# A change to a kernel

A Trainium2 kernel in raw Bass. Each change is traced through the code before it is run; then its result is given, and at the end why.

## The inputs

From the reference program:

~~~python
D_MODEL = 1024
BATCH = 1
SEQ = 128
DEPTH = 1
DEC_BATCH = 1
DEC_SEQ = 512
PAST_LEN = 256
GRID_W = 64
ATT_WIDTH = D_MODEL // 2
CONV_WIDTH = D_MODEL - ATT_WIDTH
HEAD_DIM = 64
N_ATT_HEADS = ATT_WIDTH // HEAD_DIM
CONV_K = 3
WIN_ROWS_MAX = 8
WIN_COLS = 16
COL_BLOCK = 16
KEY_SPAN = COL_BLOCK + WIN_COLS
N_COL_BLOCKS = GRID_W // COL_BLOCK
CTX_Q_BLOCK = 128
N_GROUPS = 4
EXPERTS_PER_GROUP = 4
N_EXPERTS = N_GROUPS * EXPERTS_PER_GROUP
TOP_K = 2
D_EXPERT = D_MODEL // 4
ALPHA = (2 * DEPTH) ** 0.25
BETA = (8 * DEPTH) ** -0.25
LN_EPS = 1e-5
NEG_INF = -1e30
kernel_name = "hybrid_natten_shortconv_hmoe_diffusion_step"
_drawn_inputs = setup_inputs
def setup_inputs(seed: int = 0) -> dict:
    key = jax.random.key(seed)
    ks = jax.random.split(key, 22)
    D = D_MODEL
    mix = ATT_WIDTH + CONV_WIDTH
    def nrm(k, shape, s):
        return s * jax.random.normal(k, shape, jnp.float32)
    return {
        "x_prompt": nrm(ks[0], (BATCH, SEQ, D), 1.0),
        "x_sample": nrm(ks[1], (DEC_BATCH, DEC_SEQ, D), 1.0),
        "cache_k": nrm(ks[2], (DEC_BATCH, DEPTH, N_ATT_HEADS, PAST_LEN, HEAD_DIM), 1.0),
        "cache_v": nrm(ks[3], (DEC_BATCH, DEPTH, N_ATT_HEADS, PAST_LEN, HEAD_DIM), 1.0),
        "c": nrm(ks[4], (DEC_BATCH, D), 1.0),
        "c_ctx": nrm(ks[5], (D,), 1.0),
        "w_ada": nrm(ks[6], (DEPTH, D, 6 * D), 0.5 * D ** -0.5),
        "b_ada": nrm(ks[7], (DEPTH, 6 * D), 0.02),
        "w_in": nrm(ks[8], (DEPTH, D, 3 * ATT_WIDTH + 3 * CONV_WIDTH), D ** -0.5),
        "conv_w": nrm(ks[9], (DEPTH, CONV_K, CONV_WIDTH), CONV_K ** -0.5),
        "rpb": nrm(ks[10], (DEPTH, N_ATT_HEADS, 2 * WIN_ROWS_MAX - 1, 2 * WIN_COLS - 1), 0.1),
        "w_out": nrm(ks[11], (DEPTH, mix, D), BETA * mix ** -0.5),
        "ln1_g": 1.0 + nrm(ks[12], (DEPTH, D), 0.02),
        "ln1_b": nrm(ks[13], (DEPTH, D), 0.02),
        "w_router_group": nrm(ks[14], (DEPTH, D, N_GROUPS), D ** -0.5),
        "b_router_group": nrm(ks[15], (DEPTH, N_GROUPS), 0.01),
        "w_router_expert": nrm(ks[16], (DEPTH, D, N_EXPERTS), D ** -0.5),
        "b_router_expert": nrm(ks[17], (DEPTH, N_EXPERTS), 0.01),
        "w_expert_in": nrm(ks[18], (DEPTH, N_EXPERTS, D, 2 * D_EXPERT), D ** -0.5),
        "w_expert_out": nrm(ks[19], (DEPTH, N_EXPERTS, D_EXPERT, D), BETA * D_EXPERT ** -0.5),
        "ln2_g": 1.0 + nrm(ks[20], (DEPTH, D), 0.02),
        "ln2_b": nrm(ks[21], (DEPTH, D), 0.02),
    }
def setup_inputs(seed=0):
    import zlib
    import numpy as np
    out = dict(_drawn_inputs(seed))
    spreads = {}
    factors = {'cache_k': 8.0,
     'cache_v': 6.845,
     'rpb': 64.0,
     'ln1_g': 2.789,
     'b_router_group': 159.06,
     'b_router_expert': 45.259,
     'ln2_g': 25.804,
     'ln2_b': 23.994,
     'ln1_b': 3.844}
    for name, (base, spread) in spreads.items():
        noise = np.random.default_rng([zlib.crc32(name.encode()), seed]).standard_normal(out[name].shape)
        drawn = base * np.exp(spread * noise) if base else spread * noise
        out[name] = __import__('jax').numpy.asarray(drawn.astype(out[name].dtype))
    for name, factor in factors.items():
        out[name] = (out[name] * factor).astype(out[name].dtype)
    return out
~~~

## The kernel

This version passes the check below. Parts that the changes do not touch are left out, as marked.

~~~python
import concourse.bass as bass
from concourse import mybir
from contextlib import ExitStack
def build(nc, ins, outs):
    fp32 = mybir.dt.float32
    fp32r = mybir.dt.float32r
    bf16 = mybir.dt.bfloat16
    i32 = mybir.dt.int32
    ALU = mybir.AluOpType
    ACT = mybir.ActivationFunctionType
    AX = mybir.AxisListType
    NS = ins["x_sample"].shape[1]
# ... lines 13 to 15 left out
    P = 128
    KD = D // P
    NT = TOK // P
    TS = NS // P
# ... lines 20 to 50 left out
    C_ID, C_TRI, C_MASK = 0, P, 2 * P
# ... lines 52 to 60 left out
    C_END = C_SEL + 2
    ctx = ExitStack()
    with ctx:
# ... lines 64 to 74 left out
        const = sb("const", [P, C_END])
# ... lines 76 to 86 left out
        PS = ctx.enter_context(nc.psum_tensor("PS", [P, 8, 512], fp32))
        ones = rows
        ident = const[:, C_ID:C_ID + P]
        back = const[:, C_BACK:C_BACK + P]
        tri = const[:, C_TRI:C_TRI + P]
        sel = const[:, C_SEL:C_SEL + 2]
        mask3 = const[:, C_MASK:C_MASK + 3 * SPAN].rearrange("p (a k) -> p a k", a=3)
# ... lines 94 to 105 left out
        x_nat = g1[:, :].rearrange("p (t d) -> p t d", t=NT)
        qT = g1[:, 0:HP * TOK].rearrange("p (m t) -> p m t", m=HP)
        kT = g1[:, HP * TOK:2 * HP * TOK].rearrange("p (m t) -> p m t", m=HP)
        x1 = x_nat
        x_strip = [x_nat[:, :, k * P:(k + 1) * P] for k in range(KD // 2)]
# ... lines 111 to 153 left out
        before = uni[:, 7984:7984 + 2 * NE].rearrange("p (b e) -> p b e", b=2)
        both = uni[:, 8016:8016 + 2 * NE].rearrange("p (b e) -> p b e", b=2)
# ... lines 156 to 223 left out
        s_xt = sem("x_transposed")
# ... lines 225 to 227 left out
        s_hp = sem("h_modulated_prompt")
# ... lines 229 to 353 left out
        def acc_read(eng, i):
            if i < 4:
                eng.wait_ge(s_acc_a, i + 1)
            elif i < 12:
                eng.wait_ge(s_acc_d, i - 3)
            else:
                eng.wait_ge(s_acc_a, i - 7)
        def w_used(eng, i):
            eng.wait_ge(s_acc, SUM0[i + 1])
        def overflow_chunks(eng):
            eng.wait_ge(s_over, 1)
            return eng.value_load(over_i[0:1, 0:1], min_val=0, max_val=MORE)
        def ada_bank(a):
            return (5, 6, 7, 4)[a]
        def sum_banks(i):
            return ((5, 6), (0, 1), (2, 3), (4, 7))[i] if i < 4 else (2 * (i % 2), 2 * (i % 2) + 1)
        T_ORDER = [NT - 1] + list(range(NT - 1))
        H2 = NT + 1
        def cond_of(t):
            return 1 if t == NT - 1 else 0
        OUT_BANK = [2 * ((n + 1) % 2) for n in range(NT)]
        def out_rows(t):
            return outs["y_prompt"][0] if t == NT - 1 else outs["y_sample"][0][t * P:(t + 1) * P, :]
        @block.sync
        def _(sp):
            sp.wait_ge(s_rpz, 1)
            sp.dma_start(rows[96:104, :], ins["c"][0].rearrange("(k c) -> k c", c=P)).then_inc(s_small, 16)
            sp.dma_start(rows[104:112, :], ins["c_ctx"].rearrange("(k c) -> k c", c=P)).then_inc(s_small, 16)
            sp.dma_start(rows[0:48, :], ins["b_ada"][0].rearrange("(s c) -> s c", c=P)).then_inc(s_small, 16)
            sp.dma_start(rows[64:76, :], ins["conv_w"][0].rearrange("k (m c) -> (k m) c", c=P)).then_inc(s_small, 16)
            def load_chunk(c, halves=(0, 1)):
                b, old = SLOT[c], LAST[c]
                for h in halves:
                    if old is not None and old[0] == "w":
                        sp.wait_ge(s_wlo, 2 * old[1] + h + 1)
                    elif old is not None and old[1] < NEAR:
                        sp.wait_ge(s_ada, 2 * old[1] + h + 1)
                    elif old is not None:
                        sp.wait_ge(s_adl, 2 * KD * (old[1] - NEAR) + KD * (h + 1))
                    sp.dma_start(raw_slot(b)[:, 4 * h:4 * h + 4, :], chunk_src(*c)[:, 4 * h:4 * h + 4, :]).then_inc(s_raw[b][h], 16)
            def mod_vector(dst, v, j):
                sp.dma_start(dst.rearrange("p (s c) -> p s c", s=KD),
                             dap(mod_dram, (v * KD * 2 + j) * P, [[0, P], [2 * P, KD], [1, P]])).then_inc(s_vec[j], 16)
            def load_third(a, h):
                sp.dma_start(raw_3[:, 4 * h:4 * h + 4, :], chunk_src("a", a)[:, 4 * h:4 * h + 4, :]).then_inc(s_raw3[h], 16)
            def load_x(h):
# ... lines 400 to 410 stand in the diff
                sp.wait_ge(s_ada, 3 + h)
                load_third(3, h)
            load_chunk(("w", 0), (1,))
            for c in STREAM[3:]:
                load_chunk(c)
            sp.wait_ge(s_wlo, 2 * (NW - 1))
            for b in range(2):
                sp.wait_ge(s_vout[b], 16 * (TS // 2))
            for n, step in ((0, 3), (1, 1)):
                for j in range(2):
                    for r in range(4):
                        src = dap(v_dram, ((4 * j + r) * GRID + KEY0[n]) * AW,
                                  [[AW, SPAN], [(KEY0[n + step] - KEY0[n]) * AW, 2], [1, AW]])
                        sp.dma_start(vblk[SPAN * r:SPAN * r + SPAN, 2 * n + j:2 * (n + step) + j + 1:2 * step, :],
                                     src).then_inc(s_vb, 16)
            sp.wait_ge(s_wlo, E0)
            sp.wait_ge(s_clo, 4)
            sp.wait_ge(s_mrd, 16)
            mod_vector(gate_a[1], 0, 1)
            mod_vector(lin_a[1], 2, 1)
            sp.dma_start(ln1_g, dap(ins["ln1_g"], 0, [[0, P], [1, D]])).then_inc(s_vec[1], 16)
            sp.dma_start(ln1_b, dap(ins["ln1_b"], 0, [[0, P], [1, D]])).then_inc(s_vec[1], 16)
            mod_vector(gate_a[0], 0, 0)
            mod_vector(lin_a[0], 2, 0)
            sp.wait_ge(s_yz, 32)
            sp.wait_ge(s_o, NV)
            sp.wait_ge(s_kps, 1)
            sp.dma_start(x1[:, NT - 1, :], ins["x_prompt"][0]).then_inc(s_xr[1], 16)
            mod_vector(lin_b[1], 1, 1)
            mod_vector(lin_b[0], 1, 0)
            sp.dma_start(x1[:, 0:TS, :], ins["x_sample"][0].rearrange("(t p) d -> p t d", p=P)).then_inc(s_xr[0], 16)
            def expert_in(e, h):
                slot = e % 2
                if h == 0 or e < 2:
                    sp.wait_ge(s_wlo, e + E0 - 1)
                else:
                    sp.wait_ge(s_wlp, e - 1)
                if e == 1:
                    sp.wait_ge(s_h2, 1 if h == 0 else H2)
                src = we_in[e].rearrange("(k p) n -> p k n" if e == 0 else "(p k) n -> p k n", p=P)
                sp.dma_start(raw_slot(slot)[:, 4 * h:4 * h + 4, :], src[:, 4 * h:4 * h + 4, :]).then_inc(s_raw[slot][h], 16)
            def expert_out(e):
                slot = e % 2
                if e < 2:
                    sp.wait_ge(s_h2, H2)
                    sp.wait_ge(s_h2t, NT)
# ... lines 457 to 504 left out
        def _(pool):
# ... lines 506 to 607 left out
                    nc.gpsimd.memset(small[:, 102:103], 0.0).then_inc(s_gi, 1)
            pool.wait_ge(s_pre, 16 * (NT - 1))
            for n, t in enumerate(T_ORDER[:-1]):
                pool.wait_ge(s_fin, n + 1)
                pool.dma_start(out_rows(t), fin_y[:, n, 1, :], accum_op=ALU.add).then_inc(s_done, 16)
        @block.scalar
        def _(act):
            act.dma_start(const[:, :], ins["const"]).then_inc(s_const, 16)
            act.wait_ge(s_small, 64)
            nc.scalar.activation(silu_t[96:112, :], rows[96:112, :], ACT.Exp, scale=-1.0).then_inc(s_silu, 1)
            def split_hi(i, halves=(0, 1)):
                if halves[0] == 0 and i >= 2:
                    w_used(act, i - 2)
                for h in halves:
                    raw_full(act, ("w", i), h)
                    half = slice(h * 4 * CH, (h + 1) * 4 * CH)
                    nc.scalar.activation(w_hi[:, i % 2, half], raw[:, SLOT["w", i], half], ACT.Copy).then_inc(s_whi, 1)
            def mod_copy(a):
                act.wait_ge(s_ada, 2 * a + 2)
                if a >= 2:
                    act.wait_ge(s_at0, a - 1)
                nc.scalar.activation(mod_row[:, a % 2, :], PS[:, ada_bank(a), :], ACT.Copy).then_inc(s_ar, 1)
            def modulate(k):
                act.wait_ge(s_mod, 1 + k // 4)
                if k >= 2:
                    act.wait_ge(s_hhi, k - 1)
                    act.wait_ge(s_hlo, k - 1)
                if k < 4:
                    act.wait_ge(s_xt, k + 1)
                    x_s, x_p = PS[:, k, :].rearrange("p (t c) -> p t c", t=TS), PS[:, 4, k * P:(k + 1) * P]
                else:
                    act.wait_ge(s_xc, k - 2)
                    x_s, x_p = x_strip[k - 4][:, 0:TS, :], x_strip[k - 4][:, TS, :]
                nc.scalar.activation(h_tmp[:, k % 2, 0:NS].rearrange("p (t c) -> p t c", t=TS), x_s, ACT.Identity,
                                     bias=modc[:, k, 0:1], scale=modc[:, 8 + k, 0:1]).then_inc(s_h, 1)
                nc.scalar.activation(h_tmp[:, k % 2, NS:TOK], x_p, ACT.Identity,
                                     bias=modc[:, k, 1:2], scale=modc[:, 8 + k, 1:2]).then_inc(s_hp, 1)
            def keep_x(g):
                act.wait_ge(s_xt, 5 + g)
                if g == 0:
                    nc.scalar.activation(x_nat[:, TS, 0:CH], PS[:, 7, :], ACT.Copy).then_inc(s_xc, 1)
                else:
                    nc.scalar.activation(x_strip[g - 1][:, 0:TS, :], PS[:, 3 - g % 2, :].rearrange("p (t c) -> p t c", t=TS),
                                         ACT.Copy).then_inc(s_xc, 1)
            split_hi(0, (0,))
            mod_copy(0)
# ... lines 654 to 668 stand in the diff
                               ap=[[NT * D, P], [-CB, r1 - r0], [P, NB], [-1, CB]])
            def evac(i):
                act.wait_ge(s_acc, i + 1)
                w = max(j for j in range(6) if SUM0[j] <= i)
                m = i - SUM0[w]
                b, b1 = sum_banks(i)
                if w == 0:
                    nc.scalar.activation(conv_y[:, m, 1:1 + HALF], PS[:, b, 0:HALF], ACT.Copy)
                    nc.scalar.activation(conv_y[:, m, 1 + HALF:1 + NS], PS[:, b1, 0:NS - HALF], ACT.Copy)
                    nc.scalar.activation(conv_y[:, m, 2 + NS:2 + TOK], PS[:, b1, NS - HALF:HALF], ACT.Copy).then_inc(s_acc_a, 1)
                elif w == 4:
                    r0 = HALF // GRID
                    nc.scalar.activation(q_back(m, 0, r0), PS[:, b, 0:HALF].rearrange("p (r n c) -> p r n c", n=NB, c=CB),
                                         ACT.Copy, scale=DH ** -0.5)
                    nc.scalar.activation(q_back(m, r0, ROWS), PS[:, b + 1, 0:NS - HALF].rearrange("p (r n c) -> p r n c", n=NB, c=CB),
                                         ACT.Copy, scale=DH ** -0.5)
                    nc.scalar.activation(qT[:, m, NS:TOK], PS[:, b + 1, NS - HALF:HALF], ACT.Copy,
                                         scale=DH ** -0.5).then_inc(s_acc_a, 1)
                elif w == 5:
                    nc.scalar.activation(kT[:, m, 0:HALF], PS[:, b, 0:HALF], ACT.Copy)
                    nc.scalar.activation(kT[:, m, HALF:TOK], PS[:, b + 1, 0:HALF], ACT.Copy).then_inc(s_acc_a, 1)
                else:
                    t = m
                    if t >= 2:
                        act.wait_ge(s_vout[t % 2], 16 * (t // 2))
                    else:
                        act.wait_ge(s_bd, 16)
                    nc.scalar.activation(stage[:, t % 2, :], PS[:, b, :], ACT.Copy).then_inc(s_acc_a, 1)
                    act.wait_ge(s_acc_a, i - 7)
                    if t < TS:
                        act.dma_start(v_dram[t * P:(t + 1) * P, :], stage[:, t % 2, :]).then_inc(s_vout[t % 2], 16)
                    else:
                        act.dma_start(outs["new_v"][0, 0].rearrange("h s d -> s h d"),
                                      stage[:, t % 2, :].rearrange("p (h d) -> p h d", h=HEADS)).then_inc(s_cache, 16)
            for w in range(6):
                first, end = SUM0[w], SUM0[w + 1]
                for m in range(end - first):
                    if w not in (1, 2):
                        evac(first + m)
                    if w == 5 and m == 0:
                        act.wait_ge(s_at0, NA)
                        nc.scalar.activation(late_row, PS[:, 6, 0:256], ACT.Copy).then_inc(s_ar, 1)
                    if w == 5 and m == 2:
                        act.wait_ge(s_mrow, 1)
                        nc.scalar.activation(cols[0:64, :], PS[0:64, 7, 0:P], ACT.Copy).then_inc(s_mrs, 1)
# ... lines 714 to 953 left out
        def _(dve):
# ... lines 955 to 960 left out
            link(V.memset(cond[:, :, :], 0.0))
            dve.wait_ge(s_silu, 1)
            link(V.tensor_scalar(silu_t[96:112, :], silu_t[96:112, :], 1.0, None, ALU.add))
            link(V.reciprocal(silu_t[96:112, :], silu_t[96:112, :]))
            V.tensor_tensor(rows[96:112, :], rows[96:112, :], silu_t[96:112, :], ALU.mult).then_inc(s_silu, 1)
            dve.wait_ge(s_rows, 1)
            V.tensor_copy(cols[:, :], PS[:, 7, 0:P]).then_inc(s_silu, 1)
            dve.wait_ge(s_silu, 3)
            V.tensor_copy(cond[:, :, 0:2], cols[:, 96:96 + 2 * KD].rearrange("p (j k) -> p k j", j=2)).then_inc(s_silu, 1)
            link(V.tensor_scalar(cols[:, 8:16], cols[:, 8:16], 1.0, None, ALU.add))
            def split_lo(i, halves=(0, 1)):
                for h in halves:
                    half = slice(h * 4 * CH, (h + 1) * 4 * CH)
                    dve.wait_ge(s_whi, 2 * i + h + 1)
                    V.tensor_tensor(w_lo[:, i % 2, half], raw[:, SLOT["w", i], half], w_hi[:, i % 2, half].bitcast(fp32),
                                    ALU.subtract).then_inc(s_wlo, 1)
            def mod_columns(u):
                dve.wait_ge(s_at0, 2 * u + 2)
                src = PS[:, 7, 0:32].rearrange("p (v u s j) -> p v u s j", v=2, u=2, s=4)
                dst = modc[:, 0:16, :].rearrange("p (v u s) j -> p v u s j", v=2, u=2)
                bias = cols[:, 0:16].rearrange("p (v u s) -> p v u s", v=2, u=2)
                V.tensor_tensor(dst[:, :, u], src[:, :, u], bias[:, :, u].unsqueeze(3).to_broadcast([P, 2, 4, 2]),
                                ALU.add).then_inc(s_mod, 1)
            def round_h(k):
                dve.wait_ge(s_h, k + 1)
                dve.wait_ge(s_hp, k + 1)
                V.tensor_copy(h_hi[:, k, :], h_tmp[:, k % 2, :]).then_inc(s_hhi, 1)
                dve.wait_ge(s_hhi, k + 1)
                V.tensor_tensor(h_lo[:, k, :], h_tmp[:, k % 2, :], h_hi[:, k, :].bitcast(fp32), ALU.subtract).then_inc(s_hlo, 1)
            def late_ada(a, h):
                b = a % 2
                dve.wait_ge(s_raw[1][h], 16 * NTH["a", a])
                if h == 0 and a >= NEAR + 2:
                    dve.wait_ge(s_at0, a - 1)
                for k in range(4 * h, 4 * h + 4):
                    for j in range(2):
                        acc, w = ada_sum[b][:, j, :], raw_slot(1)[:, k, :]
                        if k == 0:
                            V.tensor_scalar(acc, w, cond[:, k, j:j + 1], None, ALU.mult).then_inc(s_adl, 1)
                        else:
                            dve.wait_ge(s_adl, 2 * KD * (a - NEAR) + 2 * k + j - 1)
                            V.scalar_tensor_tensor(out=acc, in0=w, scalar=cond[:, k, j:j + 1], in1=acc,
                                                   op0=ALU.mult, op1=ALU.add).then_inc(s_adl, 1)
            split_lo(0, (0,))
            mod_columns(0)
# ... lines 1006 to 1014 stand in the diff
            dve.wait_ge(s_silu, 4)
            for h in range(2):
                late_ada(4, h)
            dve.wait_ge(s_const, 16)
            dve.wait_ge(s_bt, 16 * 3 * HEADS)
            for a in range(3):
                m = V.tensor_tensor(bias_t[:, a, :, :], bias_t[:, a, :, :],
                                    mask3[:, a, :].unsqueeze(1).to_broadcast([P, DR, SPAN]), ALU.add)
            m.then_inc(s_bm, 1)
            split_lo(2)
            AT_CONV_IN = [(5, 0), (5, 1), (6, 0), (6, 1)]
            for m in range(4):
                dve.wait_ge(s_acc_a, m + 1)
                dve.wait_ge(s_acc, 5 + m)
                b = 2 * (m % 2)
                V.tensor_tensor(conv_y[:, m, 1:1 + HALF], PS[:, b, 0:HALF], conv_y[:, m, 1:1 + HALF], ALU.mult)
                V.tensor_tensor(conv_y[:, m, 1 + HALF:1 + NS], PS[:, b + 1, 0:NS - HALF], conv_y[:, m, 1 + HALF:1 + NS], ALU.mult)
                V.tensor_tensor(conv_y[:, m, 2 + NS:2 + TOK], PS[:, b + 1, NS - HALF:HALF],
                                conv_y[:, m, 2 + NS:2 + TOK], ALU.mult).then_inc(s_acc_d, 1)
                late_ada(*AT_CONV_IN[m])
            dve.wait_ge(s_acc_d, 4)
            for m in range(4):
                link(V.tensor_scalar(conv_o[:, m, 1:2 + TOK], conv_y[:, m, 0:1 + TOK], cols[:, 64 + m:65 + m], None, ALU.mult))
                for tap in (1, 2):
                    link(V.scalar_tensor_tensor(out=conv_o[:, m, 1:2 + TOK], in0=conv_y[:, m, tap:tap + 1 + TOK],
                                                scalar=cols[:, 64 + 4 * tap + m:65 + 4 * tap + m], in1=conv_o[:, m, 1:2 + TOK],
                                                op0=ALU.mult, op1=ALU.add))
                if m == 0:
                    split_lo(3)
                dve.wait_ge(s_acc, 9 + m)
                b = 2 * (m % 2)
                V.tensor_tensor(conv_o[:, m, 1:1 + HALF], PS[:, b, 0:HALF], conv_o[:, m, 1:1 + HALF], ALU.mult)
                V.tensor_tensor(conv_o[:, m, 1 + HALF:1 + NS], PS[:, b + 1, 0:NS - HALF], conv_o[:, m, 1 + HALF:1 + NS], ALU.mult)
                V.tensor_tensor(conv_o[:, m, 2 + NS:2 + TOK], PS[:, b + 1, NS - HALF:HALF],
                                conv_o[:, m, 2 + NS:2 + TOK], ALU.mult).then_inc(s_acc_d, 1)
                if m >= 2:
                    late_ada(7, m - 2)
            split_lo(4)
            for a in (8, 9):
                for h in range(2):
                    late_ada(a, h)
            split_lo(5)
            for a in (10, 11):
                for h in range(2):
                    late_ada(a, h)
# ... lines 1060 to 1151 left out
            def choose(n):
# ... lines 1153 to 1160 left out
                link(V.tensor_scalar(e_open, const[:, C_GROUP:C_GROUP + NE], g_num, -3.0e38, ALU.not_equal, ALU.mult))
# ... lines 1162 to 1165 left out
                link(V.tensor_tensor(OH[:, n], const[:, C_NUM:C_NUM + NE].unsqueeze(1).to_broadcast([P, 2, NE]),
# ... lines 1167 to 1175 left out
                V.tensor_scalar(chunk_tok[:, n % 2], OH[:, n], const[:, C_TOK + n:C_TOK + n + 1], None, ALU.mult)
            def put(n):
# ... lines 1178 to 1183 left out
                V.tensor_tensor(slot_hot[:, n % 2], const[:, C_COL:C_COL + P].unsqueeze(1).to_broadcast([P, 2, P]),
# ... lines 1185 to 1306 left out
            def chunk_count():
                dve.wait_ge(s_xn, NT - 1)
                above = rt[:, 520:520 + NE * (NT - 1)].rearrange("p (e j) -> p e j", e=NE)
                link(V.tensor_tensor(above, cnt.unsqueeze(2).to_broadcast([P, NE, NT - 1]),
                                     const[:, C_CH + 1:C_CH + NT].unsqueeze(1).to_broadcast([P, NE, NT - 1]), ALU.is_gt))
# ... lines 1312 to 1323 left out
            def chunk_bases():
# ... lines 1325 to 1333 left out
                link_over(V.tensor_tensor(base, base, const[:, C_OVER:C_OVER + NE], ALU.add))
# ... lines 1335 to 1351 left out
            def overflow_hots():
                slots, over_at = rs[:, 100:100 + 2 * NT], rs[:, 110:110 + 2 * NT]
                NC1 = NE + MORE
                link_over(V.tensor_tensor(chunk_ge, slot_f.unsqueeze(2).to_broadcast([P, 2 * NT, NC1]),
                                     const[:, C_CH + 1:C_CH + 1 + NC1].unsqueeze(1).to_broadcast([P, 2 * NT, NC1]), ALU.is_ge))
# ... lines 1357 to 1360 left out
                link_over(V.tensor_tensor(over_4, over_4,
                                     const[:, C_TOK:C_TOK + NT].unsqueeze(2).unsqueeze(3).to_broadcast([P, NT, 2, MORE]), ALU.mult))
                V.tensor_tensor(over_hot, const[:, C_COL:C_COL + P].unsqueeze(1).to_broadcast([P, 2 * NT, P]),
                                over_at.unsqueeze(2).to_broadcast([P, 2 * NT, P]), ALU.is_equal).then_inc(s_hot, 1)
            def overflow_table():
                over_f = rs[:, 121:121 + MORE]
                le = rt[:, 360:360 + MORE * NE].rearrange("p (i e) -> p i e", i=MORE)
                link_over(V.tensor_tensor(le, ends.unsqueeze(1).to_broadcast([P, MORE, NE]),
                                          const[:, C_IOTA:C_IOTA + MORE].unsqueeze(2).to_broadcast([P, MORE, NE]), ALU.is_le))
# ... lines 1370 to 1422 left out
            def last_tile():
                n = NT - 1
                b = (NT + n) % 2
                u, z = fin_y[:, n, 0, :], fin_y[:, n, 1, :]
                V.scalar_tensor_tensor(out=z, in0=x1[:, T_ORDER[n], :], scalar=ALPHA, in1=u, op0=ALU.mult, op1=ALU.add).then_inc(s_fz, 1)
                dve.wait_ge(s_fz, NT)
                link(V.scalar_tensor_tensor(out=u, in0=z, scalar=neg_mean[:, n:n + 1], in1=fin_v[:, 2, :], op0=ALU.add, op1=ALU.mult))
                inverse(NT + n)
                for h in range(2):
                    c = slice(h * CH, (h + 1) * CH)
                    V.scalar_tensor_tensor(out=u[:, c], in0=u[:, c], scalar=rstd[:, b:b + 1], in1=fin_v[:, 3, c], op0=ALU.mult,
                                           op1=ALU.add).then_inc(s_finl, 1)
            V.tensor_scalar(alpha_id, ident, ALPHA, None, ALU.mult).then_inc(s_aid, 1)
            dve.wait_ge(s_x1g, 16)
            dve.wait_ge(s_xn, NT)
            for t in T_ORDER:
                V.tensor_tensor(x1[:, t, :], x1[:, t, :], x1_gain, ALU.mult).then_inc(s_xg, 1)
            dve.wait_ge(s_x1b, 16)
            dve.wait_ge(s_xg, NT)
            for n, t in enumerate(T_ORDER):
                if n == 1:
                    dve.wait_ge(s_gi, 2)
                V.tensor_tensor_reduce(out=x1[:, t, :], in0=x1[:, t, :], in1=x1_shift, scale=1.0, scalar=0.0, op0=ALU.add,
                                       op1=ALU.add, accum_out=x1_sum[:, n:n + 1]).then_inc(s_x1, 1)
            dve.wait_ge(s_x1, NT)
            link(V.tensor_scalar(x1_sum, x1_sum, -ALPHA / D, None, ALU.mult))
            dve.wait_ge(s_fv, 64)
            add_rows(0)
            for n in range(NT + 1):
                if n < NT:
                    gate_rows(n)
                    mean(n)
                if n + 1 < NT:
                    add_rows(n + 1)
                if 1 <= n < NT:
                    inverse(NT + n - 1)
                    centred(n - 1)
            last_tile()
        @block.tensor
        def _(pe):
            T = nc.tensor
            def three(out, lh, ll, rh, rl, first, last):
                T.matmul(out, lh, rh, start=first, stop=False)
                T.matmul(out, lh, rl, start=False, stop=False)
                return T.matmul(out, ll, rh, start=False, stop=last)
# ... lines 1468 to 1478 stand in the diff
                        raw_full(pe, ("a", a), h)
                    for g in range(4):
                        k = 4 * h + g
# ... lines 1482 to 1487 stand in the diff
                    s = 4 * ADA_COL[a] + j
                    out = PS[:, 7, 2 * s:2 * s + 2]
                    m = T.matmul(out, mod_row[:, a % 2, j * P:(j + 1) * P], sel, start=True, stop=True)
                m.then_inc(s_at0, 1)
            def reduce_late(a):
                q = a - NEAR
                pe.wait_ge(s_rpz, 8)
                pe.wait_ge(s_adl, 2 * KD * (q + 1))
                for j in range(2):
                    for h in range(2):
                        g = 2 * j + h
                        m = T.matmul(PS[32 * g:32 * g + 32, 6, 0:256], one_col[:, 31 - q:63 - q],
                                     ada_sum[a % 2][:, j, 256 * h:256 * h + 256], start=(a == NEAR), stop=(a == NA - 1))
                m.then_inc(s_at0, 1)
            def turn_late():
                pe.wait_ge(s_ar, NEAR + 1)
                for c in range(2):
# ... lines 1505 to 1513 stand in the diff
                    pe.wait_ge(s_mod, 1)
                elif g >= 3:
                    pe.wait_ge(s_xc, g - 1)
                for j in range(4):
                    if g == 0:
                        m = T.transpose(PS[:, 7, j * P:(j + 1) * P], x_nat[:, TS, (4 + j) * P:(5 + j) * P], ident)
                    else:
                        m = T.transpose(PS[:, 3 - g % 2, j * P:(j + 1) * P], x_nat[:, j, (3 + g) * P:(4 + g) * P], ident)
                m.then_inc(s_xt, 1)
            def project(w, m, ks=range(KD)):
                wh, wl = w_slot(w_hi, w), w_slot(w_lo, w)
                i = SUM0[w] + m
                if i >= 4:
                    acc_read(pe, i - 2)
                for k in ks:
                    if m == 0 and k % 4 == 0:
                        pe.wait_ge(s_wlo, 2 * w + k // 4 + 1)
                    if w == 0 and m == 0:
                        pe.wait_ge(s_hlo, k + 1)
                        if k == 0:
                            pe.wait_ge(s_ar, 2)
                    f, l = k == 0, k == KD - 1
                    a, b = wh[:, k, m * P:(m + 1) * P], wl[:, k, m * P:(m + 1) * P]
                    for h in range(2):
                        out = PS[:, sum_banks(i)[h], 0:HALF]
                        sl = slice(h * HALF, (h + 1) * HALF)
                        T.matmul(out, a, h_hi[:, k, sl], start=f, stop=False)
                        T.matmul(out, a, h_lo[:, k, sl], start=False, stop=False)
                    for h in range(2):
                        out = PS[:, sum_banks(i)[h], 0:HALF]
                        sl = slice(h * HALF, (h + 1) * HALF)
                        mm = T.matmul(out, b, h_hi[:, k, sl], start=False, stop=l)
# ... lines 1546 to 1571 stand in the diff
            project(0, 3, range(4))
            def project_v(t):
                wh, wl = w_slot(w_hi, 3), w_slot(w_lo, 3)
                i = SUM0[3] + t
                acc_read(pe, i - 2)
                ts = slice(t * P, (t + 1) * P)
                for k in range(KD):
                    if t == 0 and k % 4 == 0:
                        pe.wait_ge(s_wlo, 6 + k // 4 + 1)
                    mm = three(PS[:, 2 * (i % 2), :], h_hi[:, k, ts], h_lo[:, k, ts], wh[:, k, :], wl[:, k, :], k == 0, k == KD - 1)
                mm.then_inc(s_acc, 1)
            REDUCE_AT = {(1, 0): 4, (2, 0): 5, (2, 2): 6, (3, 1): 7, (3, 3): 8, (4, 0): 9, (4, 2): 10, (5, 0): 11}
            for w in range(6):
                for m in range(NT if w == 3 else 4):
                    if w == 3:
                        project_v(m)
                    else:
                        project(w, m, range(4, KD) if w == 0 else range(KD))
                    if (w, m) in REDUCE_AT:
                        reduce_late(REDUCE_AT[w, m])
                    if w == 5 and m == 1:
                        turn_late()
                    if w == 5 and m == 2:
                        pe.wait_ge(s_mod, 3)
                        T.transpose(PS[0:64, 7, 0:P], modc[:, 16:48, :].rearrange("p s j -> p (s j)"), ident).then_inc(s_mrow, 1)
                if w == 4:
                    pe.wait_ge(s_ck, 32)
                    for m in range(HP):
                        for j in range(2):
                            mm = T.transpose(PS[:, 4 + m // 2, (2 * (m % 2) + j) * P:(2 * (m % 2) + j + 1) * P],
                                             ck_nat[:, j, m * P:(m + 1) * P], ident)
                    mm.then_inc(s_ckt, 1)
            def scores(v):
                if v >= 2:
                    pe.wait_ge(s_p, 2 * (v - 2) + 2)
                bank = 2 * (v % 2)
                if v < PAIRS:
                    g, n = v // NB, v % NB
                    for r in (0, DH):
                        q = qT[r:r + DH, g, n * P:(n + 1) * P]
                        keys = kT[r:r + DH, g, 0:NS].rearrange("p (w c) -> p w c", c=GRID)[:, :, KEY0[n]:KEY0[n] + SPAN]
                        T.matmul(PS[:, bank + r // DH, 0:LOC], q, keys, start=True, stop=True)
                    for r in (0, DH):
                        q = qT[r:r + DH, g, n * P:(n + 1) * P]
                        mm = T.matmul(PS[:, bank + r // DH, LOC:LOC + PAST], q, ck_T[r:r + DH, g, :], start=True, stop=True)
                else:
                    for j in range(4):
                        for r in (0, DH):
                            mm = T.matmul(PS[:, bank + r // DH, j * P:(j + 1) * P], qT[r:r + DH, j, NS:TOK], kT[r:r + DH, j, NS:TOK],
                                          start=True, stop=True)
                mm.then_inc(s_s, 1)
            def turn(v):
                if v >= 1:
                    pe.wait_ge(s_pts, v)
                for side in range(2):
                    pe.wait_ge(s_pn, 2 * v + side + 1)
                    for j in range(4):
                        mm = T.transpose(PS[:, 4 + side, j * P:(j + 1) * P], prob[:, 2 * (v % 2) + side, j * P:(j + 1) * P],
                                         back if v < PAIRS else ident)
                mm.then_inc(s_pt, 1)
            def values(v):
# ... lines 1633 to 1635 left out
                if v < PAIRS:
# ... lines 1637 to 1639 left out
                    for j in range(4):
                        for side in range(2):
                            h, r = 2 * g + side, side * DH
                            vals = vblk[:, 2 * n + j, h * DH:(h + 1) * DH] if j < 2 else ctx_v[:, j - 2, h * DH:(h + 1) * DH]
                            mm = T.matmul(PS[r:r + DH, 6 + g % 2, n * P:(n + 1) * P], vals, prob_T[v % 2][side][:, j * P:(j + 1) * P],
                                          start=(j == 0), stop=(j == 3))
                else:
                    pe.wait_ge(s_mlo, HP - 1)
                    for j in range(4):
                        for side in range(2):
                            h, r = 2 * j + side, side * DH
                            mm = T.matmul(PS[r:r + DH, 6, j * P:(j + 1) * P], stage[:, 0, h * DH:(h + 1) * DH],
# ... lines 1652 to 1663 left out
            for v in range(NV + 2):
                if v < NV:
                    scores(v)
                if v == 0:
                    for m in range(HP):
                        mm = T.transpose(PS[:, 6, m * P:(m + 1) * P], kT[:, m, NS:TOK], ident)
# ... lines 1670 to 1700 left out
            def turn_h2(n):
                if n >= 1:
                    pe.wait_ge(s_h2c, 2 * n)
                for h in range(2):
                    if n == NT - 1 or h == 0:
                        pe.wait_ge(s_h2, n + 1 + h)
                    for k in range(4 * h, 4 * h + 4):
                        mm = T.transpose(PS[:, 4 + h, (k % 4) * P:(k % 4 + 1) * P], h2_held[n][:, k, :], ident)
                    if n == NT - 1 or h == 1:
                        mm.then_inc(s_h2t, 1)
            def router(n):
# ... lines 1712 to 1714 left out
                for k in range(KD):
                    if k % 4 == 0:
                        pe.wait_ge(s_h2c, 2 * n + 1 + k // 4)
                    mm = T.matmul(PS[:, 2 if n == NT - 1 else 6, 0:NR], h2_T[:, k, :], wr[:, k, :], start=(k == 0), stop=(k == KD - 1))
                mm.then_inc(s_lg, 1)
            def gather_first(n):
                pe.wait_ge(s_o0, n + 1)
                if n == 0:
                    pe.wait_ge(s_mor, NT - 1)
                    pe.wait_ge(s_zero, 1)
                    for h in range(2):
                        T.matmul(PS[:, h, :], zeros.bitcast(bf16)[:, 0:P], zeros.bitcast(bf16)[:, 0:1].to_broadcast([P, CH]),
                                 start=True, stop=False)
                for k in range(KD):
                    mm = T.matmul(PS[:, k // 4, (k % 4) * P:(k % 4 + 1) * P], h2_held[n][:, k, :], hot_0[:, n, :],
# ... lines 1730 to 1732 left out
            def rank(n):
                pe.wait_ge(s_one, n + 1)
                out = PS[:, 3 if n == NT - 1 else 6, 32:32 + NE]
                T.matmul(out, tri, both[:, n % 2, :], start=True, stop=False)
                T.matmul(out, ones[:, :], before[:, n % 2, :], start=False, stop=True).then_inc(s_pos, 1)
            def fill(n):
                pe.wait_ge(s_plr, n + 1)
                for c in range(2):
                    mm = T.matmul(PS[:, 7, 0:NE], slot_hot[:, n % 2, c, :], chunk_tok[:, n % 2, c, :],
# ... lines 1742 to 1766 left out
            T.matmul(PS[:, 6, 64:64 + NE], ones[:, :], before[:, NT % 2, :], start=True, stop=True).then_inc(s_cnt, 1)
            def turn_rows(c, b, over=False):
# ... lines 1769 to 1776 left out
                for k in range(KD):
                    mm = T.transpose(PS[:, 2 + k // 4, (k % 4) * P:(k % 4 + 1) * P], hg[:, b, k::KD], ident)
# ... lines 1779 to 1809 left out
            def turn_act(c, b):
# ... lines 1811 to 1813 left out
                for k in range(2):
                    mm = T.transpose(PS[:, 4, k * P:(k + 1) * P], sil[:, 2, k::2], ident)
                mm.then_inc(s_at, 1)
            def overflow_list():
                pe.wait_ge(s_hot, 1)
                for i in range(2 * NT):
                    mm = T.matmul(PS[:, 5, 0:MORE], over_hot[:, i, :], over_tok[:, i, :], start=(i == 0), stop=(i == 2 * NT - 1))
# ... lines 1821 to 1848 left out
            def residual(n):
# ... lines 1850 to 1852 left out
                for h in range(2):
                    T.matmul(PS[:, 2 * (n % 4) + h, :], alpha_id, x1[:, T_ORDER[n], h * CH:(h + 1) * CH], start=True, stop=False)
            def gated(n):
                pe.wait_ge(s_fm, n + 1)
                for h in range(2):
                    mm = T.matmul(PS[:, 2 * (n % 4) + h, :], ident, fin_y[:, n, 0, h * CH:(h + 1) * CH], start=False, stop=True)
# ... lines 1859 to 1864 left out
def constants():
    import numpy as np
    P, NE, CAP, NT, MORE, SPAN, CB, NS = 128, 16, 128, 5, 10, 32, 16, 8
    ident = np.eye(P, dtype=np.float32)
# ... lines 1869 to 1882 left out
    return np.concatenate([ident, tri, *masks, np.tile(row, (P, 1)), tok.astype(np.float32),
                           np.tile(iota, (P, 1)).astype(np.float32), ident[::-1],
# ... lines 1885 to 1891 left out
def kernel(**inputs):
# ... lines 1893 to 1901 left out
    for name in _INS + ["const"]:
# ... lines 1903 to 1908 left out
    return tuple(r.results[0][f"out_{name}"] for name, _ in _OUTS)
~~~

## The check

Each version is built for the chip and then run in the instruction-level simulator with its race detector on. The run must end, and the outputs must be finite and agree with the reference within bounds. A version can fail by a data race, a semaphore race, a deadlock, NaN or inf, wrong values, a read of memory that it has not written, or a refusal by the build. The simulator fills memory that was never written with NaN and refuses most reads of bytes that still belong to an earlier tile. The race detector takes semaphore waits and drains, with what follows from them, as order. Queue order serves between TensorE's matmuls and transposes, except in the row-tile case below; on another engine it does not order a compute instruction's write after an earlier compute instruction's read, whatever the distance. It also counts as data races, when nothing orders them, two engines on one PSUM bank and 32-partition quadrant, reads included; two matmuls from different row tiles of one tiling mode into one bank and quadrant; and two Pool instructions in which different Q7 cores both read or both write the same 16 partitions, the cores being counted from each operand's start partition. A wait on an engine's compute instruction covers its earlier compute instructions. Most reads of SBUF or PSUM bytes last written under another tensor's name are refused, padding included.

## Change 1, to the kernel above

~~~diff
--- before.py
+++ after.py
@@ -400,11 +400,11 @@
                 c = slice(h * CH, (h + 1) * CH)
                 sp.dma_start(x_nat[:, 0:TS, c], ins["x_sample"][0][:, c].rearrange("(t p) d -> p t d", p=P)).then_inc(s_x[h], 16)
                 sp.dma_start(x_nat[:, TS, c], ins["x_prompt"][0][:, c]).then_inc(s_x[h], 16)
-            load_x(0)
             load_chunk(("w", 0), (0,))
             load_chunk(("a", 0))
             for h in range(2):
                 load_third(1, h)
+            load_x(0)
             load_x(1)
             load_chunk(("a", 2))
             for h in range(2):
@@ -654,15 +654,18 @@
             mod_copy(1)
             for k in range(4):
                 modulate(k)
-            for g in range(3):
-                keep_x(g)
+            keep_x(0)
             mod_copy(2)
+            keep_x(1)
+            keep_x(2)
             mod_copy(3)
             keep_x(3)
             keep_x(4)
-            for k in range(4, KD):
-                modulate(k)
+            modulate(4)
+            modulate(5)
             split_hi(0, (1,))
+            modulate(6)
+            modulate(7)
             split_hi(1)
             def q_back(m, r0, r1):
                 return bass.AP(tensor=g1, offset=m * TOK + P - 1 - CB * r0,
@@ -1006,9 +1009,11 @@
             for k in range(4):
                 round_h(k)
             mod_columns(1)
-            for k in range(4, KD):
-                round_h(k)
+            round_h(4)
+            round_h(5)
             split_lo(0, (1,))
+            round_h(6)
+            round_h(7)
             split_lo(1)
             for at in (0, NS + 1, TOK + 2):
                 link(V.memset(conv_y[:, :, at:at + 1], 0.0))
@@ -1468,11 +1473,11 @@
             pe.wait_ge(s_const, 16)
             pe.wait_ge(s_silu, 2)
             T.transpose(PS[:, 7, 0:P], rows[:, :], ident).then_inc(s_rows, 1)
-            def ada(a):
+            def ada(a, halves=(0, 1)):
                 src = raw_3 if a % 2 else raw_slot(SLOT["a", a])
                 if a == 2:
                     pe.wait_ge(s_xc, 1)
-                for h in range(2):
+                for h in halves:
                     if a % 2:
                         pe.wait_ge(s_raw3[h], 16 * (a // 2 + 1))
                     else:
@@ -1482,6 +1487,9 @@
                         m = T.matmul(PS[32 * g:32 * g + 32, ada_bank(a), :], cond[:, k, :], src[:, k, :],
                                      start=(h == 0), stop=(h == 1))
                     m.then_inc(s_ada, 1)
+            def busy(n):
+                for _ in range(n):
+                    T.matmul(PS[:, 3, P:512], ident, const[:, 0:512 - P], start=True, stop=True)
             def fold(a):
                 pe.wait_ge(s_ar, a + 1)
                 for j in range(4):
@@ -1505,9 +1513,12 @@
                     m = T.transpose(PS[:, 7, c * P:(c + 1) * P], late_row[:, c * P:(c + 1) * P], ident)
                 m.then_inc(s_at0, 1)
             def turn_x(k):
+                if k == 0:
+                    for j in range(4):
+                        T.transpose(PS[:, 4, j * P:(j + 1) * P], x_nat[:, TS, j * P:(j + 1) * P], ident)
                 for t in range(TS):
-                    T.transpose(PS[:, k, t * P:(t + 1) * P], x_nat[:, t, k * P:(k + 1) * P], ident)
-                T.transpose(PS[:, 4, k * P:(k + 1) * P], x_nat[:, TS, k * P:(k + 1) * P], ident).then_inc(s_xt, 1)
+                    m = T.transpose(PS[:, k, t * P:(t + 1) * P], x_nat[:, t, k * P:(k + 1) * P], ident)
+                m.then_inc(s_xt, 1)
             def turn_group(g):
                 if g == 0:
                     pe.wait_ge(s_x[1], 32)
@@ -1546,26 +1557,36 @@
                 if l:
                     mm.then_inc(s_acc, 1)
             pe.wait_ge(s_silu, 4)
+            busy(8)
+            ada(0, (0,))
+            busy(2)
+            ada(0, (1,))
+            busy(2)
+            ada(1, (0,))
+            fold(0)
+            busy(1)
+            ada(1, (1,))
+            busy(1)
+            fold(1)
+            busy(1)
             pe.wait_ge(s_x[0], 32)
             for k in range(4):
                 turn_x(k)
-            ada(0)
-            ada(1)
-            fold(0)
-            fold(1)
             project(0, 0, range(1))
             turn_group(0)
-            project(0, 0, range(1, 4))
+            project(0, 0, range(1, 2))
+            project(0, 1, range(2))
+            project(0, 0, range(2, 4))
+            project(0, 1, range(2, 4))
             ada(2)
             turn_group(1)
             turn_group(2)
-            ada(3)
+            ada(3, (0,))
             fold(2)
-            project(0, 1, range(2))
+            ada(3, (1,))
+            turn_group(3)
             fold(3)
-            turn_group(3)
             turn_group(4)
-            project(0, 1, range(2, 4))
             pe.wait_ge(s_xc, 5)
             project(0, 2, range(4))
             pe.wait_ge(s_mod, 2)
~~~

### Trace

1. Hunks in order.
- SP: `load_x(0)` moves behind the `("w",0)` half, `("a",0)` and `load_third(1,h)` loads. Touches `s_x[0]`, `x_nat`.
- ACT: `mod_copy(2)` moves between `keep_x(0)` and `keep_x(1)`; `split_hi(0,(1,))` moves between `modulate(5)` and `modulate(6)`.
- DVE: `split_lo(0,(1,))` moves between `round_h(5)` and `round_h(6)`.
- PE `ada` gains `halves`.
- PE gains `busy(n)`: writes `PS[:, 3, 128:512]`, reads `ident` and `const[:, 0:384]`.
- `turn_x`: the four bank-4 prompt transposes all move to k=0; `s_xt` rises on the last bank-k transpose.
- PE order: `ada(0)`, `ada(1)`, `fold(0)`, `fold(1)` go before `turn_x`, with `busy` between; `project(0,1)` moves before `ada(2)`; `ada(3)` is split round `fold(2)`; `turn_group(3)` comes before `fold(3)`.

2. `busy`. Operands are fp32 SBUF, output 384 fp32 columns inside one bank. `const` is written by DMA under that name, and `pe.wait_ge(s_const, 16)` heads the PE stream; `C_END` exceeds 384, since `mask3` alone ends at 256+96=352 and `back` adds 128. Bank 3 has no reader until `modulate(3)`, which waits `s_xt >= 4`, raised after `turn_x(3)` overwrites all 512 columns. Every `busy` precedes `turn_x(0)`. All these matmuls use full 128-partition operands, so queue order serves. `start=True` clears the bits of bank 3 only, so the open `ada` groups in banks 5 and 6 stay intact.

3. Split `ada`. Bank `ada_bank(0)=5`, quadrant g: h=0 starts, h=1 accumulates. `s_ada` runs 1,2 (a=0), 3,4 (a=1), 5,6, 7,8 as before. `fold(0)` writes bank 7 between the halves of `ada(1)` in bank 6. It waits `s_ar >= 1`, from `mod_copy(0)`, which needs `s_ada >= 2`, already raised. ACT first runs `split_hi(0,(0,))`, needing only the first SP load. ACT reading bank 5 while PE writes banks 6 and 3: distinct banks. `fold(0)` overwrites bank 7 after DVE's `cols` copy; `s_silu >= 4` covers that. `fold(1)` waits `s_ar >= 2`; `mod_columns(0)` waits `s_at0 >= 2`. No bank-7 write follows until `turn_group(0)`, behind `s_mod >= 1`.

4. `turn_x` and bank 4. After the change `s_xt >= 1` covers all bank-4 writes, as the Trainium skill's page "PSUM — Partial Sum Buffer" states matmuls complete in program order. `modulate(0)` reads banks 0 and 4 while PE writes banks 1..3; `modulate(k)` reads bank k after `s_xt >= k+1`. With `s_mod >= 1` now arriving before `turn_x`, the old layout would have collided in bank 4; the move removes that.

5. Does `project(0,1)` overwrite banks 0,1 too early? `sum_banks(1) = (0,1)`, read by `modulate(0)` and `modulate(1)`. It now follows `project(0,0,range(1,2))`, which waits `s_hlo >= 2`. `round_h(1)` waits `s_h >= 2` and `s_hp >= 2`, raised by `modulate(1)`'s reads, covering `modulate(0)` too. Closed. Its k=0,1 read `h_hi`/`h_lo` under the same wait; k=2,3 follow waits `s_hlo >= 3, 4`. `s_wlo >= 1` was taken at m=0, k=0. `project(0,0)` into banks 5,6 waits `s_ar >= 2`. `modulate(2)` and `(3)` read banks 2,3,4 meanwhile: no overlap with 0,1,5,6,7.

6. `turn_group(0)` writes bank 7 (`s_xt` 5); `keep_x(0)` reads it and writes `x_nat[:, TS, 0:CH]`, whose PE readers were the bank-4 transposes, covered by `s_xt >= 5`. `ada(2)` writes bank 7 after `s_xc >= 1`, giving `s_ada` 6. `turn_group(1)` writes bank 2 and `turn_group(2)` bank 3; PE has passed `s_hlo >= 4`, so `modulate(2)`, `(3)` are done.

7. Bank 7 again. `mod_copy(2)` waits `s_ada >= 6`, `s_at0 >= 1`, reads bank 7, `s_ar` 3. `fold(2)` waits `s_ar >= 3` before writing bank 7. `fold(3)` waits `s_ar >= 4`; `mod_columns(1)` waits `s_at0 >= 4`. No other engine reads bank 7 between these.

8. `ada(3)` into bank 4. ACT's last bank-4 read is `modulate(3)`, covered through `s_hlo >= 4`. h=0 waits `s_raw3[0] >= 32`, h=1 `s_raw3[1] >= 32`; both waits sit inside the `h` loop. SP reloads `raw_3` after `s_ada >= 3+h`. `fold(2)` between the halves touches bank 7 only. `mod_copy(3)` waits `s_ada >= 8` and `s_at0 >= 2` for `mod_row[:,1]`. During it PE writes bank 2: different bank.

9. `turn_group(3)` writes bank 2 after `s_xc >= 2` (`keep_x(1)` read bank 2); `turn_group(4)` writes bank 3 after `s_xc >= 3`. Cycle test. ACT: keep_x(0) [xt 5], mod_copy(2) [ada 6], keep_x(1) [xt 6], keep_x(2) [xt 7], mod_copy(3) [ada 8], keep_x(3) [xt 8], keep_x(4) [xt 9]. PE: ada(2), tg1 (xt 6), tg2 (7), ada(3,0), fold(2) [ar 3], ada(3,1), tg3 [xc 2] (8), fold(3) [ar 4], tg4 [xc 3] (9), then `s_xc >= 5`. Each bracket is met by an earlier step. `keep_x(g)` writes column strip g-1 of the sample tiles, read by `turn_x` and covered by `s_xt`; the groups read columns from 512 up.

10. SP. `ada(0)`, `ada(1)` need the first loads, issued without waits on PE. `load_x` comes next, then `("a",2)`, whose slot wait depends on `LAST`; the `SLOT` and `LAST` tables are left out. A wait on `s_ada` 1..2 or `s_wlo >= 1` is reached without any later SP load. `x_nat` loads carry no wait, and `s_x[0] >= 32` takes both DMAs in full. `("w",0)` half 1 follows `load_third(3,h)`; its possible waits (`s_ada` up to 6) need nothing from the late ACT work.

11. ACT/DVE interleave. ACT: `modulate(4)` needs `s_mod >= 2`, `s_hlo >= 3`, `s_xc >= 2`; `modulate(5)` `s_hlo >= 4`; `split_hi(0,(1,))` raises `s_whi` to 2; `modulate(6)` needs `s_hlo >= 5`, `modulate(7)` `s_hlo >= 6`. DVE: `round_h(4)`, `round_h(5)` give `s_hlo` 5, 6 before `split_lo(0,(1,))` waits `s_whi >= 2`, which ACT raises after `modulate(5)`. `round_h(6)` then waits `s_h >= 7`. No cycle, and counts keep their order: `s_wlo` 2 still means half 1 of chunk 0, 3 and 4 chunk 1. PE's k=4 waits `s_wlo >= 2` and `s_hlo >= k+1` per k.

12. Accumulation bits. Banks 0,1 start with `start=True` at k=0 after `turn_x`, and nothing else writes them until k=4..7. Banks 5,6 likewise. Banks 2,3 are restarted by `project(0,2)` after `s_xc >= 5`; banks 4,7 by `project(0,3)` after `s_mod >= 2`, which follows `fold(3)` and so `mod_copy(3)`.

13. Weighing. No fault was found. The riskiest new access is `project(0,1,range(2))` writing banks 0,1 early, closed by `pe.wait_ge(s_hlo, k + 1)` at k=1 of `project(0,0)`. The `busy` matmuls land in a bank that is overwritten before any read. The version is expected to pass.

Verdict before the run: it passes the check (chance of passing: 88 in 100).

### Result

The version passed the check. It also gave the right result on a Trainium2 chip.

## Why change 1 passed

A near version failed with a data race:

~~~text
PsumBankConflict: PSUM bank conflict (core 0): Activation READ(PS) and the earlier PE WRITE(PS) both use PSUM bank 4, partitions 0-31, and nothing orders them: the earlier instruction is PE instruction #60 and engine Activation is only synchronized with PE instructions through #45.
Prior Instruction I-2964 :  PE Matmult out=[dt.float32@PS_set+2432:[[4096, 128], [1, 128]]] in=[dt.float32@const_set:[[700, 128], [1, 128]], dt.float32@g1_set+4480:[[5120, 128], [1, 128]]] start_tensor_calc=True stop_tensor_calc=True is_transpose=True tile_size=(128, 128) tile_position=(0, 0)  update:S[x_transposed]++1
[cut]
~~~

From that version to this one:

~~~diff
--- before.py
+++ after.py
@@ -1514,7 +1514,10 @@
                 m.then_inc(s_at0, 1)
             def turn_x(k):
+                if k == 0:
+                    for j in range(4):
+                        T.transpose(PS[:, 4, j * P:(j + 1) * P], x_nat[:, TS, j * P:(j + 1) * P], ident)
                 for t in range(TS):
-                    T.transpose(PS[:, k, t * P:(t + 1) * P], x_nat[:, t, k * P:(k + 1) * P], ident)
-                T.transpose(PS[:, 4, k * P:(k + 1) * P], x_nat[:, TS, k * P:(k + 1) * P], ident).then_inc(s_xt, 1)
+                    m = T.transpose(PS[:, k, t * P:(t + 1) * P], x_nat[:, t, k * P:(k + 1) * P], ident)
+                m.then_inc(s_xt, 1)
             def turn_group(g):
                 if g == 0:
~~~

The change puts `fold(0)` and `fold(1)` ahead of `turn_x`. That removes an order the earlier kernel relied on. There `modulate(0)` waited `s_mod >= 1`, which needs `fold(1)`, and `fold(1)` followed all four `turn_x` calls, so every bank-4 transpose was done before ACT read `PS[:, 4, ...]`.

After the change only `act.wait_ge(s_xt, k + 1)` guards that read. The block `if k == 0: for j in range(4): T.transpose(PS[:, 4, ...])` keeps it right, because it puts all four bank-4 transposes of `turn_x` ahead of the first `s_xt` increment.

The near version lacks that block. I-2964 writes `PS_set+2432`, which is 4·512+384, from `g1_set+4480`, which is 4·1024+384: the prompt transpose of `turn_x(3)`. With 40 PE instructions before `turn_x` and five per call, `turn_x(0)` ends at #45 and `turn_x(3)` at #60. The reader is therefore `modulate(0)`, whose wait `s_xt >= 1` reaches #45 and which reads columns 0 to 127.

The message names the shared bank and quadrant. The deciding rule is in the Trainium skill's page "PSUM — Partial Sum Buffer": two engines on one bank and quadrant collide even at different columns, and the colliding reader mostly gets wrong data. The near version on a chip: not run.

The trace in hindsight. Step 4 decided it: it saw that `s_mod >= 1` now arrives before `turn_x` and that the old layout would collide in bank 4, which is the near version's failure. One number in step 10 is wrong. Step 13 ranked `project(0,1,range(2))` as the riskiest access, while the only failing run shown is the bank-4 read. Step 10 rested on the left-out `SLOT` and `LAST` tables, and its "possible waits (`s_ada` up to 6)" was a guess set too high: both halves of `("w", 0)` take the same `LAST` entry, and half 0 is issued before any `ada` load, so half 1 cannot carry an `s_ada` wait of its own, and the printed wait just ahead of it, `sp.wait_ge(s_ada, 3 + h)`, ends at 4. Step 3 rested on the left-out `raw_full`. The run ending settles that these waits form no cycle. The message's row length of 700 for `const` confirms the bound in step 2.

To carry over. When a reordering of the TensorE stream lets a consumer's first wait be met earlier, list every PSUM bank that consumer reads and check that all writes to the same bank and quadrant, at any column, lie before the increment it still waits on, or themselves wait for the read.
